# A change to a kernel

A Trainium2 kernel in raw Bass. Each change is traced through the code before it is run; then its result is given, and at the end why.

## The inputs

From the reference program:

~~~python
D_MODEL = 1024
BATCH = 1
SEQ = 512
DEPTH = 2
RMS_EPS = 1e-6
LN_EPS = 1e-5
NEG_INF = -1e30
NSA_HEADS = 8
NSA_KV_HEADS = 2
NSA_GROUP = NSA_HEADS // NSA_KV_HEADS
HEAD_DIM = 64
CMP_BLOCK = 32
CMP_STRIDE = 16
CMP_HIDDEN = 256
SEL_BLOCK = 64
SEL_TOPK = 16
WINDOW = 512
Q_BLOCK = 64
FORCE_BONUS = 1e4
SSM_HEADS = 8
SSM_HEAD_DIM = 64
SSM_D_INNER = SSM_HEADS * SSM_HEAD_DIM
SSM_GROUPS = 2
SSM_STATE = 128
SSM_CONV = 4
SSM_CHUNK = 128
SSM_BC_DIM = SSM_GROUPS * SSM_STATE
SSM_CONV_DIM = SSM_D_INNER + 2 * SSM_BC_DIM
GMLP_WIDTH = 2 * D_MODEL
GMLP_GROUPS = 8
GMLP_GROUP_DIM = GMLP_WIDTH // GMLP_GROUPS
GMLP_CHUNK = 128
FFN_HIDDEN = -(-8 * D_MODEL // (3 * 256)) * 256
NSA_Q_DIM = NSA_HEADS * HEAD_DIM
NSA_KV_DIM = NSA_KV_HEADS * HEAD_DIM
NSA_GATE_DIM = 3 * NSA_HEADS
EVEN_SPLITS = (NSA_Q_DIM,) + (NSA_KV_DIM,) * 6 + (NSA_GATE_DIM, SSM_D_INNER, SSM_CONV_DIM, SSM_HEADS)
EVEN_SPLIT_POINTS = [int(v) for v in np.cumsum(EVEN_SPLITS)[:-1]]
def setup_inputs(seed: int = 0) -> dict:
    key = jax.random.key(seed)
    k = jax.random.split(key, 24)
    ne, no = (DEPTH + 1) // 2, DEPTH // 2
    f32 = jnp.float32
    def normal(kk, shape, scale):
        return scale * jax.random.normal(kk, shape, f32)
    dt0 = jnp.exp(jax.random.uniform(k[12], (ne, SSM_HEADS), f32, math.log(1e-3), math.log(1e-1)))
    return {
        'x': normal(k[0], (BATCH, SEQ, D_MODEL), 1.0),
        'norm_gains': 1.0 + normal(k[1], (DEPTH, 4, D_MODEL), 0.05),
        'ffn_w_gate': normal(k[2], (DEPTH, D_MODEL, FFN_HIDDEN), D_MODEL ** -0.5),
        'ffn_w_up': normal(k[3], (DEPTH, D_MODEL, FFN_HIDDEN), D_MODEL ** -0.5),
        'ffn_w_down': normal(k[4], (DEPTH, FFN_HIDDEN, D_MODEL), FFN_HIDDEN ** -0.5),
        'ev_w_in': normal(k[5], (ne, D_MODEL, EVEN_IN_DIM), D_MODEL ** -0.5),
        'ev_w_out': normal(k[6], (ne, EVEN_MIX_DIM, D_MODEL), EVEN_MIX_DIM ** -0.5),
        'nsa_cmp_pe': normal(k[7], (ne, 2, CMP_BLOCK, HEAD_DIM), 0.1),
        'nsa_cmp_w1': normal(k[8], (ne, 2, CMP_BLOCK * HEAD_DIM, CMP_HIDDEN), (CMP_BLOCK * HEAD_DIM) ** -0.5),
        'nsa_cmp_w2': normal(k[9], (ne, 2, CMP_HIDDEN, HEAD_DIM), CMP_HIDDEN ** -0.5),
        'ssm_conv_w': normal(k[10], (ne, SSM_CONV, SSM_CONV_DIM), SSM_CONV ** -0.5),
        'ssm_conv_b': normal(k[11], (ne, SSM_CONV_DIM), 0.02),
        'ssm_dt_bias': dt0 + jnp.log(-jnp.expm1(-dt0)),
        'ssm_a_log': jnp.log(jax.random.uniform(k[13], (ne, SSM_HEADS), f32, 1.0, 16.0)),
        'ssm_d': 1.0 + normal(k[14], (ne, SSM_HEADS), 0.1),
        'ssm_norm_w': 1.0 + normal(k[15], (ne, SSM_D_INNER), 0.05),
        'od_w_in': normal(k[16], (no, D_MODEL, 2 * GMLP_WIDTH), D_MODEL ** -0.5),
        'od_ln_w': 1.0 + normal(k[17], (no, GMLP_WIDTH), 0.05),
        'od_ln_b': normal(k[18], (no, GMLP_WIDTH), 0.02),
        'od_w_s': normal(k[19], (no, GMLP_GROUPS, GMLP_CHUNK, GMLP_CHUNK), GMLP_CHUNK ** -0.5),
        'od_b_s': 1.0 + normal(k[20], (no, GMLP_GROUPS, GMLP_CHUNK), 0.05),
        'od_w_out': normal(k[21], (no, GMLP_WIDTH, D_MODEL), GMLP_WIDTH ** -0.5),
    }
def setup_inputs(seed=0):
    import zlib
    import numpy as np
    out = dict(_drawn_inputs(seed))
    spreads = {}
    factors = {}
    for name, (base, spread) in spreads.items():
        noise = np.random.default_rng([zlib.crc32(name.encode()), seed]).standard_normal(out[name].shape)
        drawn = base * np.exp(spread * noise) if base else spread * noise
        out[name] = jnp.asarray(drawn.astype(out[name].dtype))
    for name, factor in factors.items():
        out[name] = (out[name] * factor).astype(out[name].dtype)
    return out
~~~

## The kernel

This version passes the check below. Parts that the changes do not touch are left out, as marked.

~~~python
import numpy as np
D_MODEL = 1024
SEQ = 512
RMS_EPS, LN_EPS = 1e-6, 1e-5
HEADS, GROUPS, HEAD_DIM = 8, 2, 64
CMP_BLOCK, CMP_STRIDE, CMP_HIDDEN = 32, 16, 256
N_CMP = (SEQ - CMP_BLOCK) // CMP_STRIDE + 1
SSM_INNER, SSM_STATE, CONV_TAPS = 512, 128, 4
WIDTH = 2 * D_MODEL
FFN = 2816
P = 128
KT = D_MODEL // P
TT = SEQ // P
FT = FFN // P
WT = WIDTH // P
SLOTS = 4
UNIT = 1024
TAIL = 4
U_VV = 0
U_XBC = U_VV + 3
U_C = U_XBC + 8
U_Z = U_C + 2
U_KS = U_Z + 4
U_Q = U_KS + 2
U_OUT0 = U_Q + 4
U_GU0 = U_OUT0 + KT
U_DN0 = U_GU0 + 2 * FT
U_V = U_DN0 + FT
U_U = U_V + WT
# ... lines 30 to 32 left out
U_END = U_DN1 + FT
ROWS_END = (U_GU0, U_V, U_GU1, U_END)
C_Q, C_KC, C_VC, C_KS, C_VS, C_KW, C_VW, C_GATE, C_Z, C_XBC, C_DT = (
    0, 512, 640, 768, 896, 1024, 1152, 1280, 1304, 1816, 2840)
N_GATE = 3 * HEADS
VV = 256 + N_GATE + HEADS
COLS0 = 32 + 8 + 4 + 64
MASKED = 1e33
C_PAD = N_CMP + N_CMP % 2
FLOOR = 1e29
def build(nc, x, gains, stream, cols, w1, w2, dt_bias, a_log, d_skip, w_s, b_s, out):
# ... lines 44 to 47 left out
    ALU = mybir.AluOpType
    ACT = mybir.ActivationFunctionType
    AX = mybir.AxisListType
    ds = bass.ds
    base = [16512 // 4]
    def at(name, shape, dt=f32, where=None):
        size = int(np.prod(shape[1:])) * (2 if dt is bf16 else 4)
        if where is None:
            where = base[0]
            base[0] += -(-size // 32) * 8
            assert base[0] * 4 <= 229344, (name, base[0] * 4)
        return nc.alloc_sbuf_tensor_at(name, list(shape), dt, offset=where * 4)
# ... lines 60 to 79 left out
    ARENA = FT * SEQ * 2
# ... lines 81 to 83 left out
    def inner(name, shape, dt=f32, where=None):
        w = a[0] if where is None else where
        t = at(name, shape, dt, where=w)
        if where is None:
            a[0] += -(-int(np.prod(shape[1:])) // 8) * 8
            assert a[0] <= arena + ARENA, (name, a[0] - arena - ARENA)
        return t
    q_even = inner("q_even", [P, 4, SEQ], f32r)
# ... lines 92 to 101 left out
    q_odd = inner("q_odd", [P, 4, SEQ], f32r, where=xbc_at)
# ... lines 103 to 110 left out
    BN = inner("BN", [P, TT, 256], where=late); late += 1024
# ... lines 112 to 153 left out
    with ctx:
        ps = ctx.enter_context(nc.psum_tensor("ps", [P, 8, 512], f32))
        def sem(name):
            return ctx.enter_context(nc.semaphore(name))
        raw_loaded = [sem(f"raw_loaded{i}") for i in range(SLOTS)]
        hi_done, lo_done, unit_used = sem("hi_done"), sem("lo_done"), sem("unit_used")
# ... lines 160 to 172 left out
        q_lo, k1_hi, k1_lo = sem("q_lo"), sem("k1_hi"), sem("k1_lo")
        q_out, ka_out, kd_out, c_out, v_out = sem("q_out"), sem("ka_out"), sem("kd_out"), sem("c_out"), sem("v_out")
# ... lines 175 to 184 left out
        ysq_done, yr_done, yn_done, y_tr, mixs_hi, mixs_lo = (
            sem("ysq_done"), sem("yr_done"), sem("yn_done"), sem("y_tr"), sem("mixs_hi"), sem("mixs_lo"))
# ... lines 187 to 197 left out
        PAIRS = HEADS // 2
        def transposed_bank(k, t):
            return 2 * (TT - 1 - t) if k == 0 else 2 * t
        @block.sync
        def _(sp):
            def load(u, i=0):
                s = u % SLOTS
                if u >= SLOTS:
                    sp.wait_ge(lo_done, 4 * (u // 4 + i) + s - 3)
                src = stream[ds(4 * i + u, 1), :, :].rearrange("a p n -> (a p) n")
                sp.dma_start(raw[:, s, :], src).then_inc(raw_loaded[s], 16)
            def loads(u0, u1):
                turns = (u1 - u0) // 4
                if turns > 1:
                    with sp.Fori(0, turns) as i:
                        for j in range(4):
                            load(u0 + j, i)
                    u0 += 4 * turns
                for u in range(u0, u1):
                    load(u)
            def gain(dst, layer, k, signal):
                sp.dma_start(dst[:], gains[layer, k:k + 1, :].broadcast_to([P, D_MODEL])).then_inc(signal, 16)
# ... lines 220 to 267 left out
        def _(act):
            def split_hi(u, i=0):
                s = u % SLOTS
                n = 4 * (u // 4 + i) + s
                act.wait_ge(raw_loaded[s], 16 * (u // 4 + i) + 16)
                if u >= SLOTS:
                    act.wait_ge(unit_used, n - 3)
                nc.scalar.activation(whi[:, s, :], raw[:, s, :], ACT.Copy).then_inc(hi_done, 1)
            junk_writer = []
            def junk_free(sem_, count):
                if junk_writer:
                    act.wait_ge(*junk_writer.pop())
                junk_writer.append((sem_, count))
            def post_square(m, t):
                n = 4 * m + t
                if t < TT - 1:
                    act.wait_ge(rows_done, 3 * m + t + 1)
                else:
                    act.wait_ge(unit_used, ROWS_END[m])
                junk_free(postsq_done, n + 1)
                nc.scalar.activation(junk[:], ps[:, 2 * t:2 * t + 2, :].rearrange("p b n -> p (b n)"), ACT.Square,
                                     accum_out=stat[:, 0, n:n + 1]).then_inc(postsq_done, 1)
            def pre_square(k, t):
                n = 4 * k + t
                if k == 0:
                    act.wait_ge(x_loaded[t], 16)
                else:
                    act.wait_ge(h_ready, n - 3)
                junk_free(presq_done, n + 1)
                nc.scalar.activation(junk[:], h[:, t, :], ACT.Square,
                                     accum_out=stat[:, 1, n:n + 1]).then_inc(presq_done, 1)
            def pre_hi(k, t):
                n = 4 * k + t
                act.wait_ge(transposed, n + 1)
                b0 = transposed_bank(k, t)
                nc.scalar.activation(yhi[:, :, t * P:t * P + P],
                                     ps[:, b0:b0 + 2, :].rearrange("p b (k n) -> p (b k) n", n=P),
                                     ACT.Copy).then_inc(yhi_done, 1)
# ... lines 306 to 335 left out
            for u in range(2, 4):
                split_hi(u)
            for u in range(4, 7):
                split_hi(u)
            act.wait_ge(unit_used, U_VV + 3)
            nc.scalar.activation(gates[:], ps[:, 4:8, 256:256 + N_GATE], ACT.Exp, scale=-1.0).then_inc(gate_exp, 1)
            act.wait_ge(dt_in, 1)
            nc.scalar.activation(sm[:, 2, :], sm[:, 1, :], ACT.Exp).then_inc(sp_exp, 1)
            nc.scalar.activation(sm[:, 3, 0:8], small["alog"][:], ACT.Exp).then_inc(a_exp, 1)
            act.wait_ge(dt_w, 1)
            nc.scalar.activation(sm[:, 5, :], sm[:, 4, :], ACT.Ln).then_inc(sp_ln, 1)
            split_hi(7)
            act.wait_ge(cums_done, 2)
            nc.scalar.activation(sm[:, 9, :], ps[:, 4, 0:32], ACT.Exp).then_inc(ssm_exp, 1)
            nc.scalar.activation(sm[:, 10, :], ps[:, 4, 32:64], ACT.Exp).then_inc(ssm_exp, 1)
            act.wait_ge(dst_in, 1)
            nc.scalar.activation(sm[:, 11, :], sm[:, 12, :], ACT.Exp).then_inc(ssm_exp, 1)
            split_hi(8)
            for j in range(8):
                act.wait_ge(conv_done, j + 1)
                nc.scalar.activation(xbcT[:, j, :], tmp[:, j % 2, :], ACT.Silu).then_inc(xbc_ready, 1)
                split_hi(9 + j)
            for j in range(2):
                act.wait_ge(unit_used, U_C + j + 1)
                nc.scalar.copy(cT[:, j, :], ps[:, j, :]).then_inc(c_out, 1)
            for u in range(17, 21):
                split_hi(u)
            for t in range(TT):
                if t == 0:
# ... lines 365 to 369 left out
            for j in range(2):
                act.wait_ge(unit_used, U_KS + j + 1)
                for e in range(2):
                    nc.scalar.copy(kh0[64 * e:64 * e + 64, j, :], ps[0:64, 2 + j, :]).then_inc(ka_out, 1)
                split_hi(21 + j)
            for c in range(TT):
                act.wait_ge(xb_tr, c + 1)
                nc.scalar.copy(xN[:, c, :], ps[:, c % 2, :]).then_inc(xn_out, 1)
            def y_square(c):
                for g in range(2):
                    act.wait_ge(y_gated, 2 * c + 1)
                    junk_free(ysq_done, 2 * c + g + 1)
                    nc.scalar.activation(junk[:, 0:256], zN[:, c, 256 * g:256 * g + 256], ACT.Square,
                                         accum_out=stat[:, 2, 2 * c + g:2 * c + g + 1]).then_inc(ysq_done, 1)
            for c in range(TT):
                act.wait_ge(ssm_seg, c + 1)
                if c:
                    act.wait_ge(m_done, 2 * c)
                for hd in range(HEADS):
                    nc.scalar.activation(dec[:, hd, :], ps[:, hd // 4, (hd % 4) * P:(hd % 4) * P + P], ACT.Exp,
                                         bias=sm[:, 8, 8 * c + hd:8 * c + hd + 1]).then_inc(dec_done, 1)
                act.wait_ge(unit_used, U_Q + c + 1)
                nc.scalar.mul(q_even[0:64, c, :], ps[0:64, 6 + c % 2, :], -HEAD_DIM ** -0.5).then_inc(q_out, 1)
                nc.scalar.mul(q_odd[64:128, c, :], ps[64:128, 6 + c % 2, :], -HEAD_DIM ** -0.5).then_inc(q_out, 1)
                split_hi(23 + c)
                if c:
                    y_square(c - 1)
            y_square(3)
            widths = [(3, 0), (2, 512), (0, 896), (1, 1024)]
            def exps(j):
                b = j % 2
                for idx, (qt, off) in enumerate(widths):
                    act.wait_ge(biased, 4 * j + idx + 1)
                    w = (qt + 1) * P
                    nc.scalar.activation(prob[:, b, off:off + w], prob[:, b, off:off + w], ACT.Exp,
                                         bias=att[:, b, qt:qt + 1], scale=-1.0,
                                         accum_out=att[:, 2 + b, qt:qt + 1]).then_inc(exp_done, 1)
                if j % 2 == 0:
                    act.wait_ge(cbiased, j // 2 + 1)
                    for qt in range(TT):
                        nc.scalar.activation(pc[:, qt, :], pc[:, qt, :], ACT.Exp, bias=att[:, 4, qt:qt + 1],
                                             scale=-1.0, accum_out=att[:, 5, qt:qt + 1]).then_inc(cexp_done, 1)
            exps(0)
            for j in range(4):
                act.wait_ge(y_tr, 1)
                nc.scalar.activation(yhi[:, 4 + j, :], ps[:, 3 + j, :], ACT.Identity,
                                     scale=small["nw"][:, j:j + 1]).then_inc(mixs_hi, 1)
            nc.scalar.copy(kh1[:], ksD[:, :, 1, :]).then_inc(k1_hi, 1)
            for j in range(2 * HEADS):
                if j % 4 == 1 and j > 1:
                    act.wait_ge(pv_done, j - 1)
                    nc.scalar.copy(yhi[:, j // 4 - 1, :], ps[:, 7, :]).then_inc(mixa_hi, 1)
                if j + 1 < 2 * HEADS:
                    exps(j + 1)
                act.wait_ge(p_tr, j + 1)
                if j >= 2:
                    act.wait_ge(pv_done, j - 1)
                nc.scalar.copy(probT[:, j % 2, 0:512], ps[:, 3, :]).then_inc(pt_act, 1)
# ... lines 428 to 430 left out
            for r in range(4):
                split_hi(U_OUT0 + 4 + r)
            boundary(0, U_GU0)
            def ffn(layer, u_gu, u_dn):
                f_base = FT * layer
                def tile(i, e, first):
# ... lines 437 to 442 left out
                    nc.scalar.activation(tmp[:, e, :], ps[:, 2 * e, :], ACT.Silu).then_inc(silu_done, 1)
                    split_hi(u + 4, i)
                    act.wait_ge(mult_done, f_base + f + 1)
                    nc.scalar.copy(hidhi[:, f, :] if first else hidhi[:, ds(f, 1), :].rearrange("p a n -> p (a n)"),
                                   tmp[:, 2 + e, :]).then_inc(hidhi_done, 1)
                    split_hi(u + 5, i)
                for e in range(2):
                    tile(0, e, True)
# ... lines 451 to 453 left out
                for r in range(2):
                    split_hi(u_dn + 4 + r)
                with act.Fori(0, 3) as i:
                    for j in range(4):
                        split_hi(u_dn + 6 + j, i)
                for r in range(18, FT):
                    split_hi(u_dn + r)
            ffn(0, U_GU0, U_DN0)
            boundary(1, U_V)
            for qr in range(4):
                for j in range(3):
                    if qr == 0 and j == 2:
                        act.wait_ge(ws_tr, 1)
                        nc.scalar.copy(wsT[:].rearrange("p g t -> p (g t)"),
# ... lines 468 to 492 left out
        def _(pool):
            steps = [0]
            def step(ins):
                steps[0] += 1
                ins.then_inc(pool_step, 1)
                pool.wait_ge(pool_step, steps[0])
            def rstd(dst, src, scale, eps, done):
                step(nc.gpsimd.tensor_scalar(src, src, scale, eps, ALU.mult, ALU.add))
                n = src.shape[-1]
                nc.gpsimd.tensor_tensor(dst, src, half[:, 0:n], ALU.pow).then_inc(done, 1)
            def norms(k, done_sem, row, signal, t):
                n = 4 * k + t
                pool.wait_ge(done_sem, n + 1)
                c = slice(n % 16, n % 16 + 1)
                rstd(rst_t[:, row, c], stat[:, row, c], 1.0 / D_MODEL, RMS_EPS, signal)
# ... lines 508 to 538 left out
            def boundary(m):
                for t in range(TT):
                    norms(m, postsq_done, 0, postrstd_done, t)
                    if m < 3:
                        norms(m + 1, presq_done, 1, prerstd_done, t)
            def stage(kt, slot, hi, lo, u_prev, i):
                pool.wait_ge(unit_used, 4 * (u_prev // 4 + i) + u_prev % 4 + 1)
                nc.gpsimd.tensor_copy(yhi[:, slot, :], hi[:, ds(kt, 1), :].rearrange("p a n -> p (a n)")).then_inc(staged, 1)
                nc.gpsimd.tensor_copy(ylo[:, slot, :], lo[:, ds(kt, 1), :].rearrange("p a n -> p (a n)")).then_inc(staged, 1)
            def ffn_stage(layer, u_dn):
                pool.wait_ge(hidlo_done, FT * (layer + 1))
                with pool.Fori(0, 4) as i:
                    for j in range(4):
                        stage(4 * i + 2 + j, j % 2, hidhi, hidlo, u_dn + j, i)
# ... lines 553 to 569 left out
        def _(dve):
            V = nc.vector
            steps = [0]
            def step(ins):
                steps[0] += 1
                ins.then_inc(dve_step, 1)
                dve.wait_ge(dve_step, steps[0])
            def split_lo(u, i=0):
                s = u % SLOTS
                dve.wait_ge(hi_done, 4 * (u // 4 + i) + s + 1)
                V.tensor_tensor(wlo[:, s, :], raw[:, s, :], whi[:, s, :].bitcast(f32), ALU.subtract).then_inc(lo_done, 1)
            def post_residual(m, t):
                n = 4 * m + t
                dve.wait_ge(postrstd_done, n + 1)
                if t == 0:
                    dve.wait_ge(gain_post_loaded, 16 * (m + 1))
                y = ps[:, 2 * t:2 * t + 2, :].rearrange("p b n -> p (b n)")
                V.scalar_tensor_tensor(y, y, rst_t[:, 0, n:n + 1], gain_post[:], ALU.mult,
                                       ALU.mult).then_inc(scaled_done, 1)
                dve.wait_ge(scaled_done, n + 1)
                V.tensor_tensor(h[:, t, :], h[:, t, :], y, ALU.add).then_inc(h_ready, 1)
            def pre_scale(k, t):
                n = 4 * k + t
                dve.wait_ge(prerstd_done, n + 1)
                if t == 0:
                    dve.wait_ge(gain_pre_loaded, 16 * (k + 1))
                if n >= 2:
                    dve.wait_ge(transposed, n - 1)
                V.scalar_tensor_tensor(hn[:, n % 2, :], h[:, t, :], rst_t[:, 1, n:n + 1], gain_pre[:], ALU.mult,
                                       ALU.mult).then_inc(hn_done, 1)
            def pre_lo(k, t):
                n = 4 * k + t
                dve.wait_ge(yhi_done, n + 1)
                sl = slice(t * P, t * P + P)
                b0 = transposed_bank(k, t)
                V.tensor_tensor(ylo[:, :, sl], ps[:, b0:b0 + 2, :].rearrange("p b (k n) -> p (b k) n", n=P),
                                yhi[:, :, sl].bitcast(f32), ALU.subtract).then_inc(ylo_done, 1)
            def boundary(m, u_next):
                if m == 3:
# ... lines 609 to 643 left out
            def smv(k):
                return sm[:, k, :].rearrange("p (t n) -> p t n", t=TT)
            def rowbc(ap):
                return ap.unsqueeze(1).broadcast_to([P, TT, HEADS])
# ... lines 648 to 676 left out
            for j in range(8):
# ... lines 678 to 682 left out
                for lag in (1, 2, 3):
# ... lines 684 to 687 left out
                    else:
                        ins.then_inc(conv_done, 1)
                split_lo(9 + j)
            dve.wait_ge(c_out, 2)
            dve.wait_ge(cmp_loaded, 16 * 3)
# ... lines 693 to 702 left out
            for u in range(17, 21):
                split_lo(u)
            def keys_out(kind):
                dve.wait_ge(unit_used, U_KS + kind + 1)
                for e in range(2):
                    V.tensor_copy(ksD[64 * e:64 * e + 64, kind, 1, :], ps[64:128, 2 + kind, :]).then_inc(kd_out, 1)
                dve.wait_ge(ka_out, 2 * kind + 2)
                for e in range(2):
                    V.tensor_tensor(klo[64 * e:64 * e + 64, kind, 0, :], ps[0:64, 2 + kind, :],
                                    kh0[0:64, kind, :].bitcast(f32), ALU.subtract).then_inc(kd_out, 1)
            keys_out(0)
            split_lo(21)
            dve.wait_ge(cmp_kv, 1)
            kc = ps[:, 1, 0:2 * N_CMP].rearrange("p (g c) -> p g c", g=GROUPS)
            step(V.tensor_copy(kch[:, :, 0:N_CMP], kc))
            V.tensor_tensor(kcl[:, :, 0:N_CMP], kc, kch[:, :, 0:N_CMP].bitcast(f32), ALU.subtract)
            dve.wait_ge(consts_made, 1)
            for part in (kch, kcl):
                one = ones[:, 0:GROUPS].unsqueeze(2)
                V.tensor_tensor(part[:, :, N_CMP:C_PAD], one, one, ALU.subtract)
            V.tensor_copy(vcb[0:N_CMP].rearrange("p g d -> p (g d)"), ps[0:N_CMP, 1, 128:256]).then_inc(cmp_out, 1)
            keys_out(1)
            split_lo(22)
            for c in range(TT):
                dve.wait_ge(xb_tr, c + 1)
                V.tensor_copy(BN[:, c, :], ps[:, 2 + c % 2, 0:256]).then_inc(bn_out, 1)
            dve.wait_ge(ssm_exp, 3)
            step(V.memset(prev[:], 0.0))
            def heads3(ap):
                return ap.rearrange("p (h d) -> p h d", h=HEADS)
            def colbc(k, c):
                return sm[:, k, 8 * c:8 * c + 8].unsqueeze(2).broadcast_to([P, HEADS, HEAD_DIM])
            def y_norm(c):
                for g in range(2):
                    dve.wait_ge(yr_done, 2 * c + g + 1)
                    seg = zN[:, c, 256 * g:256 * g + 256]
                    V.tensor_scalar(seg, seg, rst_t[:, 2, 2 * c + g:2 * c + g + 1], None, ALU.mult).then_inc(yn_done, 1)
            for c in range(TT):
                if c == 0:
                    dve.wait_ge(xn_out, TT)
                if c:
                    dve.wait_ge(ssm_mm, c)
                step(V.tensor_tensor(heads3(xdt[:]), heads3(xN[:, c, :]), colbc(7, c), ALU.mult))
                V.tensor_tensor(heads3(xdd[:]), heads3(xdt[:]), colbc(11, c), ALU.mult).then_inc(xd_done, 1)
                dve.wait_ge(dec_done, 8 * (c + 1))
                for g in range(2):
                    cb = ps[:, 2, P * g:P * g + P].unsqueeze(1).broadcast_to([P, 4, P])
                    V.tensor_tensor(Mt[:, 4 * g:4 * g + 4, :], dec[:, 4 * g:4 * g + 4, :], cb,
                                    ALU.mult).then_inc(m_done, 1)
                scale = -HEAD_DIM ** -0.5
                dve.wait_ge(q_out, 2 * c + 2)
                V.scalar_tensor_tensor(q_even[64:128, c, :], ps[0:64, 6 + c % 2, :], scale,
                                       q_even[0:64, c, :].bitcast(f32), ALU.mult, ALU.subtract).then_inc(q_lo, 1)
                V.scalar_tensor_tensor(q_odd[0:64, c, :], ps[64:128, 6 + c % 2, :], scale,
                                       q_odd[64:128, c, :].bitcast(f32), ALU.mult, ALU.subtract).then_inc(q_lo, 1)
                split_lo(23 + c)
                t1, t2 = tmp[:, 0, :], tmp[:, 1, :]
                step(V.tensor_tensor(heads3(t2), heads3(xN[:, c, :]),
                                     small["dsk"][:].unsqueeze(2).broadcast_to([P, HEADS, HEAD_DIM]), ALU.mult))
                dve.wait_ge(ssm_mm, c + 1)
                step(V.tensor_tensor(heads3(t1), heads3(ps[:, 4, :]), colbc(9, c), ALU.mult))
                step(V.tensor_tensor(t1, t1, ps[:, 3, :], ALU.add))
                step(V.tensor_tensor(t1, t1, t2, ALU.add))
                if c == 0:
                    dve.wait_ge(z_ready, TT)
# ... lines 768 to 776 left out
            def add_bias(j):
                hd, b = j // 2, j % 2
                dve.wait_ge(qk_done, j + 1)
                if j == 0:
                    dve.wait_ge(bias_done, HEADS + 1)
                if j >= 2:
                    dve.wait_ge(p_tr, j - 1)
                for qt, off in widths:
                    bk, c0 = where[qt]
                    w = (qt + 1) * P
                    V.tensor_tensor_reduce(out=prob[:, b, off:off + w], in0=ps[:, bk, c0:c0 + w],
                                           in1=bias[:, hd, SEQ - w:SEQ], scale=1.0, scalar=3e38, op0=ALU.add,
                                           op1=ALU.min, accum_out=att[:, b, qt:qt + 1]).then_inc(biased, 1)
                if b == 0:
                    sc = ps[:, 2, 256:256 + TT * C_PAD].rearrange("p (t c) -> p t c", t=TT)[:, :, 0:N_CMP]
                    step(V.scalar_tensor_tensor(pc[:], dcmp[:], 2.0 ** -(hd + 1), sc, ALU.mult, ALU.add))
                    step(V.tensor_reduce(out=att[:, 4, 0:4], in_=pc[:], op=ALU.min, axis=AX.X))
                    V.tensor_scalar(att[:, 4, 0:4], att[:, 4, 0:4], FLOOR, None, ALU.min).then_inc(cbiased, 1)
            def pair_lo(pr):
                dve.wait_ge(mixa_hi, pr + 1)
                V.tensor_tensor(ylo[:, pr, :], ps[:, 7, :], yhi[:, pr, :].bitcast(f32),
                                ALU.subtract).then_inc(mixa_lo, 1)
            gT = gates[:].rearrange("p t n -> p n t")
            add_bias(0)
            y_norm(TT - 1)
            def ssm_lo():
                for j in range(4):
                    dve.wait_ge(mixs_hi, j + 1)
                    V.scalar_tensor_tensor(ylo[:, 4 + j, :], ps[:, 3 + j, :], small["nw"][:, j:j + 1],
                                           yhi[:, 4 + j, :].bitcast(f32), ALU.mult, ALU.subtract).then_inc(mixs_lo, 1)
            for j in range(2 * HEADS):
                hd, b = j // 2, j % 2
# ... lines 809 to 815 left out
                if b == 0:
                    dve.wait_ge(cexp_done, 4 * (hd + 1))
                    step(V.tensor_scalar(att[:, 7, 0:4], att[:, 5, 0:4], 1e-30, None, ALU.max))
                    step(V.reciprocal(att[:, 7, 0:4], att[:, 7, 0:4]))
                    step(V.tensor_tensor(att[:, 7, 0:4], att[:, 7, 0:4], gT[:, 3 * hd, :], ALU.mult))
                    V.tensor_tensor(pc[:], pc[:], att[:, 7, 0:4].unsqueeze(2).broadcast_to([P, TT, N_CMP]),
                                    ALU.mult)
                V.tensor_copy(att[:, 6, 4:5], att[:, 6, 0:1]).then_inc(scaled, 1)
                if j == 0:
                    ssm_lo()
                if j == 1:
                    dve.wait_ge(k1_hi, 1)
                    V.tensor_tensor(klo[:, :, 1, :], ksD[:, :, 1, :], kh1[:].bitcast(f32),
                                    ALU.subtract).then_inc(k1_lo, 1)
                if j % 4 == 1 and j > 1:
                    pair_lo(j // 4 - 1)
                if j + 1 < 2 * HEADS:
                    if b == 1:
                        dve.wait_ge(p_tr, j)
                    add_bias(j + 1)
                dve.wait_ge(p_tr, j + 1)
                if j >= 2:
                    dve.wait_ge(pv_done, j - 1)
                V.tensor_copy(probT[:, b, 512:1024], ps[:, 4, :]).then_inc(pt_dve, 1)
                if b == 0:
                    V.tensor_copy(pcT[0:N_CMP, :], ps[0:N_CMP, 6, :]).then_inc(pt_dve, 1)
            pair_lo(PAIRS - 1)
            for r in range(4):
                split_lo(U_OUT0 + 4 + r)
            boundary(0, U_GU0)
            def ffn(layer, u_gu, u_dn):
                f_base = FT * layer
                def tile(i, e, first):
# ... lines 849 to 854 left out
                    V.tensor_tensor(tmp[:, 2 + e, :], tmp[:, e, :], ps[:, 2 * e + 1, :], ALU.mult).then_inc(mult_done, 1)
                    split_lo(u + 4, i)
                    dve.wait_ge(hidhi_done, f_base + f + 1)
                    row = lambda tl: tl[:, f, :] if first else tl[:, ds(f, 1), :].rearrange("p a n -> p (a n)")
                    V.tensor_tensor(row(hidlo), tmp[:, 2 + e, :], row(hidhi).bitcast(f32),
                                    ALU.subtract).then_inc(hidlo_done, 1)
                    split_lo(u + 5, i)
                for e in range(2):
                    tile(0, e, True)
# ... lines 864 to 866 left out
                for r in range(2):
                    split_lo(u_dn + 4 + r)
                with dve.Fori(0, 3) as i:
                    for j in range(4):
                        split_lo(u_dn + 6 + j, i)
                for r in range(18, FT):
                    split_lo(u_dn + r)
            ffn(0, U_GU0, U_DN0)
            boundary(1, U_V)
            for qr in range(4):
                for j in range(3):
                    split_lo(U_V + 4 * qr + 4 + j)
                if qr == 0:
                    dve.wait_ge(rowsum_done, 1)
# ... lines 881 to 908 left out
            for j in range(WT):
# ... lines 910 to 915 left out
                V.tensor_tensor(glo[:, j, :], tmp[:, 2 + j % 2, :], ghi[:, j, :].bitcast(f32),
                                ALU.subtract).then_inc(glo_done, 1)
            for r in range(4, WT):
                split_lo(U_OUT1 + r)
# ... lines 920 to 923 left out
        def _(pe):
            T = nc.tensor
            def ready(u, i=0):
                pe.wait_ge(lo_done, 4 * (u // 4 + i) + u % 4 + 1)
            def col_unit(u, bank, i=0):
                s = u % SLOTS
                ready(u, i)
                for k in range(KT):
                    hi, lo = whi[:, s, k * P:k * P + P], wlo[:, s, k * P:k * P + P]
                    T.matmul(ps[:, bank, :], hi, yhi[:, k, :], start=(k == 0), stop=False)
                    T.matmul(ps[:, bank, :], hi, ylo[:, k, :], start=False, stop=False)
                    last = T.matmul(ps[:, bank, :], lo, yhi[:, k, :], start=False, stop=(k == KT - 1))
                return last
            def row_products(s, t, hi, lo, first, last_k):
                for hf in range(2):
                    o = ps[:, 2 * t + hf, :]
                    c = slice(512 * hf, 512 * hf + 512)
                    T.matmul(o, hi[:, t * P:t * P + P], whi[:, s, c], start=first, stop=False)
                    T.matmul(o, hi[:, t * P:t * P + P], wlo[:, s, c], start=False, stop=False)
                    last = T.matmul(o, lo[:, t * P:t * P + P], whi[:, s, c], start=False, stop=last_k)
                return last
            def opening(k, u, half):
                pe.wait_ge(ylo_done, 4 * k + 2)
                ready(u)
                half(0, 0)
                pre_transpose(k, TT - 1)
                ready(u + 1)
                half(1, 0)
                pe.wait_ge(ylo_done, 4 * k + 4)
                half(0, 1).then_inc(unit_used, 1)
                half(1, 1).then_inc(unit_used, 1)
            def col_half(u, bank, side):
                s = u % SLOTS
                c = slice(256 * side, 256 * side + 256)
                for k in range(KT):
                    hi, lo = whi[:, s, k * P:k * P + P], wlo[:, s, k * P:k * P + P]
                    T.matmul(ps[:, bank, c], hi, yhi[:, k, c], start=(k == 0), stop=False)
                    T.matmul(ps[:, bank, c], hi, ylo[:, k, c], start=False, stop=False)
                    last = T.matmul(ps[:, bank, c], lo, yhi[:, k, c], start=False, stop=(k == KT - 1))
                return last
# ... lines 964 to 995 left out
            def pre_transpose(k, t):
                n = 4 * k + t
                pe.wait_ge(hn_done, n + 1)
                b0 = transposed_bank(k, t)
                for kk in range(KT):
                    last = T.transpose(ps[:, b0 + kk // 4, (kk % 4) * P:(kk % 4) * P + P],
                                       hn[:, n % 2, kk * P:kk * P + P], ident[:])
                last.then_inc(transposed, 1)
# ... lines 1004 to 1006 left out
            def wide(u, k0, k1, width, out, tiles=range(TT)):
                ready(u)
                s = u % SLOTS
                for t in tiles:
                    for kk in range(k0, k1):
                        c = slice((kk - k0) * width, (kk - k0 + 1) * width)
                        yh, yl = yhi[:, kk, t * P:t * P + P], ylo[:, kk, t * P:t * P + P]
                        T.matmul(out(t), yh, whi[:, s, c], start=(kk == 0), stop=False)
                        T.matmul(out(t), yh, wlo[:, s, c], start=False, stop=False)
                        last = T.matmul(out(t), yl, whi[:, s, c], start=False, stop=(kk == KT - 1))
                return last
            def vv_unit(r, tiles=range(TT)):
                return wide(U_VV + r, 3 * r, min(3 * r + 3, KT), VV, lambda t: ps[:, 4 + t, 0:VV], tiles)
            opening(0, U_VV, lambda j, side: vv_unit(j, range(2 * side, 2 * side + 2)))
            vv_unit(2).then_inc(unit_used, 1)
            for j in range(8):
                if j >= 4:
                    pe.wait_ge(conv_done, j - 3)
                col_unit(U_XBC + j, j % 4).then_inc(unit_used, 1)
                if j == 1:
                    pe.wait_ge(da_done, 1)
# ... lines 1028 to 1031 left out
            for j in range(2):
                pe.wait_ge(conv_done, 5 + j)
                col_unit(U_C + j, j).then_inc(unit_used, 1)
            pe.wait_ge(dst_in, 1)
            pe.wait_ge(ssm_exp, 2)
# ... lines 1037 to 1047 left out
            pe.wait_ge(conv_done, 7)
            col_unit(U_KS, 2).then_inc(unit_used, 1)
            pe.wait_ge(c_out, 2)
            pe.wait_ge(cmp_silu, 1)
# ... lines 1052 to 1061 left out
            pe.wait_ge(conv_done, 8)
            col_unit(U_KS + 1, 3).then_inc(unit_used, 1)
            pe.wait_ge(xbc_ready, 8)
            pe.wait_ge(cmp_out, 1)
# ... lines 1066 to 1093 left out
                last.then_inc(ssm_seg, 1)
            pe.wait_ge(xn_out, TT)
            pe.wait_ge(bn_out, TT)
            pe.wait_ge(consts_made, 4)
            segments(0)
            for c in range(TT):
                tok = slice(c * P, c * P + P)
                if c == 0:
                    pe.wait_ge(z_ready, 4)
                elif c >= 2:
                    pe.wait_ge(q_lo, 2 * c - 2)
                col_unit(U_Q + c, 6 + c % 2).then_inc(unit_used, 1)
                pe.wait_ge(xd_done, c + 1)
                if c:
                    pe.wait_ge(y_gated, 2 * c)
                for g in range(2):
                    T.matmul(ps[:, 4, 256 * g:256 * g + 256], xbcT[:, 6 + g, tok], prev[:, 256 * g:256 * g + 256],
                             start=True, stop=True)
                    if c < TT - 1:
                        T.matmul(ps[:, 5, 256 * g:256 * g + 256], BN[:, c, P * g:P * g + P],
                                 xdd[:, 256 * g:256 * g + 256], start=True, stop=True)
# ... lines 1115 to 1123 left out
            p_off = dict(widths)
            tr = {0: (3, 0, 0), 1: (4, 0, 512), 3: (4, 384, 896), 2: (5, 0, 1024)}
            def scores(j):
                hd, kind = j // 2, j % 2
                e, g = hd % 2, hd // 4
                q = (q_odd if e else q_even)[:, hd // 2, :]
                key_parts = ((kh1 if g else kh0)[:, kind, :], klo[:, kind, g, :])
                if j == HEADS:
                    pe.wait_ge(k1_lo, 1)
                if j:
                    pe.wait_ge(biased, 4 * j)
                    pe.wait_ge(cbiased, (j + 1) // 2)
                for qt, _ in widths:
                    bk, c0 = where[qt]
                    w = (qt + 1) * P
                    for part, keys in enumerate(key_parts):
                        last = T.matmul(ps[:, bk, c0:c0 + w], q[:, qt * P:qt * P + P], keys[:, 0:w],
                                        start=(part == 0), stop=(part == 1))
                if kind == 0:
                    for qt in range(TT):
                        for part, keys in enumerate((kch[:, g, :], kcl[:, g, :])):
                            last = T.matmul(ps[:, 2, 256 + C_PAD * qt:256 + C_PAD * (qt + 1)],
                                            q[:, qt * P:qt * P + P], keys, start=(part == 0), stop=(part == 1))
                last.then_inc(qk_done, 1)
            def values(j):
                hd, b = j // 2, j % 2
                e, g = hd % 2, hd // 4
                pe.wait_ge(pt_act, 2 * (j + 1))
                pe.wait_ge(pt_dve, (3 * (j + 1) + 1) // 2)
                if j % 4 == 0 and j:
                    pe.wait_ge(mixa_lo, j // 4)
                o = slice(64 * e, 64 * e + 64)
                for kt in (range(TT) if b == 0 else reversed(range(TT))):
                    c0 = tr[kt][2]
                    w = SEQ - kt * P
                    last = T.matmul(ps[o, 7, kt * P:SEQ], vN[:, kt, P * b + 64 * g:P * b + 64 * g + 64],
                                    probT[:, b, c0:c0 + w], start=(kt == 0 and b == 0), stop=(kt == 0 and b == 1))
                if b == 0:
                    last = T.matmul(ps[o, 7, :], vcb[0:N_CMP, g, :], pcT[0:N_CMP, :], start=False, stop=False)
                last.then_inc(pv_done, 1)
            pe.wait_ge(cmp_out, 1)
            pe.wait_ge(dec_done, 8 * TT)
            pe.wait_ge(m_done, 2 * TT)
            pe.wait_ge(q_lo, 8)
            scores(0)
            scores(1)
            pe.wait_ge(yn_done, 8)
            for j in range(4):
                for c in range(TT):
                    last = T.transpose(ps[:, 3 + j, c * P:c * P + P], zN[:, c, j * P:j * P + P], ident[:])
            last.then_inc(y_tr, 1)
            for j in range(2 * HEADS):
                hd, b = j // 2, j % 2
                if 1 <= j < 2 * HEADS - 1:
                    scores(j + 1)
                if j == 0:
                    pe.wait_ge(mixs_lo, 4)
                if j:
                    pe.wait_ge(pt_act, 2 * j)
                    pe.wait_ge(pt_dve, (3 * j + 1) // 2)
                for idx, (qt, _) in enumerate(widths):
# ... lines 1185 to 1197 left out
            pe.wait_ge(mixa_lo, PAIRS)
            rows(0, U_OUT0, KT, yhi, ylo, 4)
            def ffn(layer, k, m, u_gu, u_dn):
                f_base = FT * layer
                def tile(i, e, first):
                    u = u_gu + 2 * e
                    if not first:
                        pe.wait_ge(mult_done, f_base + 2 * i + e - 1)
                    col_unit(u, 2 * e, i).then_inc(unit_used, 1)
                    col_unit(u + 1, 2 * e + 1, i).then_inc(unit_used, 1)
                opening(k, u_gu, lambda j, side: col_half(u_gu + j, j, side))
                tile(0, 1, True)
# ... lines 1210 to 1216 left out
            def v_unit(qr, j, tiles):
# ... lines 1218 to 1220 left out
                for t in tiles:
                    if qr >= 2 and j == 0:
                        pe.wait_ge(vgelu_done, 4 * (qr - 2) + t + 1)
                    bank = 4 * (qr % 2) + t
# ... lines 1225 to 1255 left out
            for j in range(2):
                col_unit(U_U + j, j).then_inc(unit_used, 1)
            pe.wait_ge(vnorm_done, 4)
            for j in range(WT):
# ... lines 1260 to 1265 left out
            for j in range(2, WT):
                pe.wait_ge(ugelu_done, j - 1)
                col_unit(U_U + j, j % 2).then_inc(unit_used, 1)
            pe.wait_ge(mixed_done, WT)
            pe.wait_ge(glo_done, 4)
# ... lines 1271 to 1273 left out
def column_units(w):
    n = w.shape[1] // P
    return w.reshape(KT, P, n, P).transpose(2, 1, 0, 3).reshape(n, P, UNIT)
def row_units(w):
    return w.reshape(-1, P, UNIT)
def wide_units(w, c0, width):
    k = UNIT // width
    return w[:, c0:c0 + width].reshape(KT // k, k, P, width).transpose(0, 2, 1, 3).reshape(KT // k, P, UNIT)
def kernel(x, norm_gains, ffn_w_gate, ffn_w_up, ffn_w_down, ev_w_in, ev_w_out, nsa_cmp_pe, nsa_cmp_w1, nsa_cmp_w2,
# ... lines 1283 to 1287 left out
    def ffn_units(layer):
        gu = np.stack([column_units(ffn_w_gate[layer]), column_units(ffn_w_up[layer])], axis=1)
        return [gu.reshape(2 * FT, P, UNIT), row_units(ffn_w_down[layer])]
# ... lines 1291 to 1294 left out
    def columns(*firsts):
        return column_units(np.concatenate([w_in[:, c:c + P] for c in firsts], axis=1))
# ... lines 1297 to 1310 left out
    for name, v in (("x", x), ("gains", norm_gains), ("stream", stream), ("cols", cols),
# ... lines 1312 to 1314 left out
        args.append(nc.dram_tensor("in_" + name, v.shape, mybir.dt.float32, kind="ExternalInput").ap())
    out = nc.dram_tensor("out_h", (1, SEQ, D_MODEL), mybir.dt.float32, kind="ExternalOutput").ap()
# ... lines 1317 to 1320 left out
~~~

## The check

Each version is built for the chip and then run in the instruction-level simulator with its race detector on. The run must end, and the outputs must be finite and agree with the reference within bounds. A version can fail by a data race, a semaphore race, a deadlock, NaN or inf, wrong values, a read of memory that it has not written, or a refusal by the build. The simulator fills memory that was never written with NaN and refuses most reads of bytes that still belong to an earlier tile. The race detector takes semaphore waits and drains, with what follows from them, as order. Queue order serves between TensorE's matmuls and transposes, except in the row-tile case below; on another engine it does not order a compute instruction's write after an earlier compute instruction's read, whatever the distance. It also counts as data races, when nothing orders them, two engines on one PSUM bank and 32-partition quadrant, reads included; two matmuls from different row tiles of one tiling mode into one bank and quadrant; and two Pool instructions in which different Q7 cores both read or both write the same 16 partitions, the cores being counted from each operand's start partition. A wait on an engine's compute instruction covers its earlier compute instructions. Most reads of SBUF or PSUM bytes last written under another tensor's name are refused, padding included.

## Change 1, to the kernel above

~~~diff
--- before.py
+++ after.py
@@ -381,6 +381,10 @@
                     junk_free(ysq_done, 2 * c + g + 1)
                     nc.scalar.activation(junk[:, 0:256], zN[:, c, 256 * g:256 * g + 256], ACT.Square,
                                          accum_out=stat[:, 2, 2 * c + g:2 * c + g + 1]).then_inc(ysq_done, 1)
+            def q_hi(c):
+                act.wait_ge(unit_used, U_Q + c + 1)
+                nc.scalar.mul(q_even[0:64, c, :], ps[0:64, 6 + c % 2, :], -HEAD_DIM ** -0.5).then_inc(q_out, 1)
+                nc.scalar.mul(q_odd[64:128, c, :], ps[64:128, 6 + c % 2, :], -HEAD_DIM ** -0.5).then_inc(q_out, 1)
             for c in range(TT):
                 act.wait_ge(ssm_seg, c + 1)
                 if c:
@@ -388,10 +392,9 @@
                 for hd in range(HEADS):
                     nc.scalar.activation(dec[:, hd, :], ps[:, hd // 4, (hd % 4) * P:(hd % 4) * P + P], ACT.Exp,
                                          bias=sm[:, 8, 8 * c + hd:8 * c + hd + 1]).then_inc(dec_done, 1)
-                act.wait_ge(unit_used, U_Q + c + 1)
-                nc.scalar.mul(q_even[0:64, c, :], ps[0:64, 6 + c % 2, :], -HEAD_DIM ** -0.5).then_inc(q_out, 1)
-                nc.scalar.mul(q_odd[64:128, c, :], ps[64:128, 6 + c % 2, :], -HEAD_DIM ** -0.5).then_inc(q_out, 1)
-                split_hi(23 + c)
+                if c < TT - 1:
+                    q_hi(c)
+                    split_hi(U_OUT0 + c)
                 if c:
                     y_square(c - 1)
             y_square(3)
@@ -410,11 +413,13 @@
                         nc.scalar.activation(pc[:, qt, :], pc[:, qt, :], ACT.Exp, bias=att[:, 4, qt:qt + 1],
                                              scale=-1.0, accum_out=att[:, 5, qt:qt + 1]).then_inc(cexp_done, 1)
             exps(0)
+            q_hi(TT - 1)
             for j in range(4):
                 act.wait_ge(y_tr, 1)
                 nc.scalar.activation(yhi[:, 4 + j, :], ps[:, 3 + j, :], ACT.Identity,
                                      scale=small["nw"][:, j:j + 1]).then_inc(mixs_hi, 1)
             nc.scalar.copy(kh1[:], ksD[:, :, 1, :]).then_inc(k1_hi, 1)
+            split_hi(U_OUT0 + TT - 1)
             for j in range(2 * HEADS):
                 if j % 4 == 1 and j > 1:
                     act.wait_ge(pv_done, j - 1)
@@ -732,6 +737,13 @@
                 return ap.rearrange("p (h d) -> p h d", h=HEADS)
             def colbc(k, c):
                 return sm[:, k, 8 * c:8 * c + 8].unsqueeze(2).broadcast_to([P, HEADS, HEAD_DIM])
+            def q_low(c):
+                scale = -HEAD_DIM ** -0.5
+                dve.wait_ge(q_out, 2 * c + 2)
+                V.scalar_tensor_tensor(q_even[64:128, c, :], ps[0:64, 6 + c % 2, :], scale,
+                                       q_even[0:64, c, :].bitcast(f32), ALU.mult, ALU.subtract).then_inc(q_lo, 1)
+                V.scalar_tensor_tensor(q_odd[0:64, c, :], ps[64:128, 6 + c % 2, :], scale,
+                                       q_odd[64:128, c, :].bitcast(f32), ALU.mult, ALU.subtract).then_inc(q_lo, 1)
             def y_norm(c):
                 for g in range(2):
                     dve.wait_ge(yr_done, 2 * c + g + 1)
@@ -749,13 +761,9 @@
                     cb = ps[:, 2, P * g:P * g + P].unsqueeze(1).broadcast_to([P, 4, P])
                     V.tensor_tensor(Mt[:, 4 * g:4 * g + 4, :], dec[:, 4 * g:4 * g + 4, :], cb,
                                     ALU.mult).then_inc(m_done, 1)
-                scale = -HEAD_DIM ** -0.5
-                dve.wait_ge(q_out, 2 * c + 2)
-                V.scalar_tensor_tensor(q_even[64:128, c, :], ps[0:64, 6 + c % 2, :], scale,
-                                       q_even[0:64, c, :].bitcast(f32), ALU.mult, ALU.subtract).then_inc(q_lo, 1)
-                V.scalar_tensor_tensor(q_odd[0:64, c, :], ps[64:128, 6 + c % 2, :], scale,
-                                       q_odd[64:128, c, :].bitcast(f32), ALU.mult, ALU.subtract).then_inc(q_lo, 1)
-                split_lo(23 + c)
+                if c < TT - 1:
+                    q_low(c)
+                    split_lo(U_OUT0 + c)
                 t1, t2 = tmp[:, 0, :], tmp[:, 1, :]
                 step(V.tensor_tensor(heads3(t2), heads3(xN[:, c, :]),
                                      small["dsk"][:].unsqueeze(2).broadcast_to([P, HEADS, HEAD_DIM]), ALU.mult))
@@ -822,7 +830,10 @@
                                     ALU.mult)
                 V.tensor_copy(att[:, 6, 4:5], att[:, 6, 0:1]).then_inc(scaled, 1)
                 if j == 0:
+                    q_low(TT - 1)
                     ssm_lo()
+                if j == 1:
+                    split_lo(U_OUT0 + TT - 1)
                 if j == 1:
                     dve.wait_ge(k1_hi, 1)
                     V.tensor_tensor(klo[:, :, 1, :], ksD[:, :, 1, :], kh1[:].bitcast(f32),
@@ -1100,9 +1111,10 @@
                 tok = slice(c * P, c * P + P)
                 if c == 0:
                     pe.wait_ge(z_ready, 4)
-                elif c >= 2:
-                    pe.wait_ge(q_lo, 2 * c - 2)
-                col_unit(U_Q + c, 6 + c % 2).then_inc(unit_used, 1)
+                elif c == 2:
+                    pe.wait_ge(q_lo, 2)
+                if c < TT - 1:
+                    col_unit(U_Q + c, 6 + c % 2).then_inc(unit_used, 1)
                 pe.wait_ge(xd_done, c + 1)
                 if c:
                     pe.wait_ge(y_gated, 2 * c)
@@ -1130,6 +1142,8 @@
                 key_parts = ((kh1 if g else kh0)[:, kind, :], klo[:, kind, g, :])
                 if j == HEADS:
                     pe.wait_ge(k1_lo, 1)
+                if j == 12:
+                    pe.wait_ge(q_lo, 8)
                 if j:
                     pe.wait_ge(biased, 4 * j)
                     pe.wait_ge(cbiased, (j + 1) // 2)
@@ -1150,7 +1164,9 @@
                 e, g = hd % 2, hd // 4
                 pe.wait_ge(pt_act, 2 * (j + 1))
                 pe.wait_ge(pt_dve, (3 * (j + 1) + 1) // 2)
-                if j % 4 == 0 and j:
+                if j == 0:
+                    pe.wait_ge(q_lo, 8)
+                elif j % 4 == 0:
                     pe.wait_ge(mixa_lo, j // 4)
                 o = slice(64 * e, 64 * e + 64)
                 for kt in (range(TT) if b == 0 else reversed(range(TT))):
@@ -1164,14 +1180,15 @@
             pe.wait_ge(cmp_out, 1)
             pe.wait_ge(dec_done, 8 * TT)
             pe.wait_ge(m_done, 2 * TT)
-            pe.wait_ge(q_lo, 8)
+            pe.wait_ge(q_lo, 6)
             scores(0)
-            scores(1)
+            col_unit(U_Q + TT - 1, 7).then_inc(unit_used, 1)
             pe.wait_ge(yn_done, 8)
             for j in range(4):
                 for c in range(TT):
                     last = T.transpose(ps[:, 3 + j, c * P:c * P + P], zN[:, c, j * P:j * P + P], ident[:])
             last.then_inc(y_tr, 1)
+            scores(1)
             for j in range(2 * HEADS):
                 hd, b = j // 2, j % 2
                 if 1 <= j < 2 * HEADS - 1:
~~~

### Trace

1. Hunks in order.
- ACT: new `q_hi(c)`, body unchanged (`unit_used`, `q_out`, banks 6/7, `q_even`, `q_odd`).
- ACT loop: `q_hi` and `split_hi(U_OUT0 + c)` only for c<3.
- ACT: `q_hi(3)` after `exps(0)`; `split_hi(U_OUT0 + 3)` after the `kh1` copy.
- DVE: new `q_low(c)` (`q_out`, `q_lo`).
- DVE loop: `q_low` and `split_lo(U_OUT0 + c)` only for c<3.
- DVE attention loop: `q_low(3)` at j=0, `split_lo(U_OUT0 + 3)` at j=1.
- PE loop: `col_unit(U_Q + c)` for c<3; the `q_lo` wait kept for c=2 only.
- `scores`: `q_lo` ≥ 8 at j=12.
- `values`: `q_lo` ≥ 8 at j=0.
- PE: wait lowered to `q_lo` ≥ 6; `col_unit(U_Q + 3, 7)` after `scores(0)`; `scores(1)` moved behind the `zN` transposes.

2. Unit numbers. U_XBC=3, U_C=11, U_Z=13, U_KS=17, U_Q=19, U_OUT0=23. So `U_OUT0 + c` equals the old `23 + c`. The order of increments on `hi_done`, `lo_done` and `unit_used` is still 23, 24, 25, 26 and 19, 20, 21, 22. Each of `q_out` and `q_lo` still counts two per c in order 0..3, from one engine.

3. Can the deferred unit 22 start? `ready(22)` waits `lo_done` ≥ 23, given by `split_lo(22)` before the DVE c loop. Slot 22%4 = 2 is next written by `split_hi(26)`, which waits `unit_used` ≥ 23, the count after unit 22. The raw load of unit 26 waits `lo_done` ≥ 23, already met. In the c loop `split_hi(23..25)` wait `unit_used` ≥ 20, 21, 22, given by units 19, 20, 21 at c=0,1,2. Slot use holds.

4. Bank 7 before unit 22. The earlier reader is `q_low(1)`. The removed wait at c=3 was `q_lo` ≥ 4; the new `pe.wait_ge(q_lo, 6)` precedes `col_unit(U_Q + TT - 1, 7)` and covers it. `q_low` waits `q_out`, so the ACT reads are covered too. Bank 6 at c=2 keeps `q_lo` ≥ 2.

5. Bank 7 after unit 22. ACT `q_hi(3)` waits `unit_used` ≥ 23; DVE `q_low(3)` waits `q_out` ≥ 8; `values(0)` writes `ps[o, 7, ...]` only after `q_lo` ≥ 8. ACT's later read of bank 7 at j=5 waits `pv_done` ≥ 4. The chain is complete.

6. Is `yhi` overwritten while unit 22 reads it? `col_unit` reads `yhi[:, k, :]`, `ylo[:, k, :]` for k=0..7. ACT writes `yhi[:, 4 + j, :]` after `y_tr` ≥ 1 and, earlier in its queue, the `unit_used` ≥ 23 wait in `q_hi(3)`. DVE `ssm_lo` writes `ylo[:, 4 + j]` after `mixs_hi`. `yhi[:, 0..3]` is written after `pv_done`. All follow unit 22.

7. Queries read by `scores`. j=0..11 use hd//2 = 0..2, covered by `q_lo` ≥ 6; j=12..15 use index 3, covered by `q_lo` ≥ 8. `q_odd` lies at `xbc_at`; the late write to `q_odd[:, 3]` follows `unit_used` ≥ 23, a PE instruction after all of the c loop's matmuls, so it comes no earlier than before.

8. The dropped cover of `q_lo` ≥ 8 before `scores(0)`. The old wait placed DVE's work up to `q_low(3)` before PE. Bank 2 reads of `cb` at c=3 are covered by `m_done` ≥ 8, banks 0/1 reads of `dec` by `dec_done` ≥ 32; both waits stay. The dictionary `where` is left out; the printed lines show bank 2 in use for scores and banks 3..6 for transposes. The old wait did not cover the c=3 reads of banks 3 and 4, which follow `q_low` in the loop, so nothing is lost there. The transposes still wait `yn_done` ≥ 8.

9. Cycle check at the start. PE order: `scores(0)`, unit 22, wait `yn_done` 8, transposes, `scores(1)` (waits `biased` ≥ 4, `cbiased` ≥ 1). DVE order: `add_bias(0)` (needs `qk_done` 1), `y_norm(3)` (needs `yr_done` 8, from GpSimd after ACT's `y_square(3)`, which precedes `exps(0)`), so `yn_done` reaches 8. ACT: `exps(0)` needs `biased` 4 and `cbiased` 1, then `q_hi(3)` needs unit 22, which needs nothing new. Then `y_tr`. DVE j=0 needs `cexp_done` 4, then `q_low(3)` needs `q_out` 8, then `ssm_lo` needs `mixs_hi`, then `add_bias(1)` needs `qk_done` 2, given by `scores(1)`, whose waits are met by `add_bias(0)`. No loop forms.

10. Cycle check around unit 26. ACT `split_hi(26)` sits before the j loop and needs only `raw_loaded[2]` and `unit_used` 23. The SP block is partly left out; its order of loads is unchanged, and load 26 depends on `lo_done` 23. `lo_done` 27 now arrives at DVE j=1; load 30 waits for it (4·7+2−3 = 27), and `split_hi(27..30)` come after the attention loop. `split_lo(26)` waits `hi_done` 27, given before ACT's j loop. It writes `wlo[:, 2]`, read by unit 22: ordered through `hi_done` 27 ← `unit_used` 23. PE at j=0 waits `mixs_lo` 4, from `ssm_lo`; `values(0)` waits `q_lo` 8, issued earlier on DVE than `pt_dve`. At j=1 PE `scores(2)` waits `biased` 8, from `add_bias(1)` at DVE j=0. Each wait has a producer that does not depend on it.

11. New PSUM overlaps. The Trainium skill, page "PSUM — Partial Sum Buffer", states that two engines on one bank and quadrant collide, reads included. While ACT and DVE read bank 7, PE transposes write banks 3..6 and `scores(1)` writes the score banks. If `where` named bank 7, the passing `values` accumulation there across j would be overwritten by `scores(j + 1)`, so bank 7 is not a score bank. `scores(1)` against ACT's reads of banks 3..6 for `mixs_hi`: in the passing order `scores(0..1)` run while DVE's c=3 still reads banks 3 and 4, and later transposes use 3..6 per `tr`, so the score banks are 0..2; widths 512+384+256+128 plus 128 compressed columns at 256 in bank 2 fit three banks. `scores(1)` overwrites them after `biased` 4 and `cbiased` 1. DVE `add_bias(0)` reads bank 2 while unit 22 writes bank 7: different banks.

12. Neighbours of moved instructions. ACT `q_hi(3)` writes `q_even[0:64, 3]`, `q_odd[64:128, 3]`; its neighbours write `pc`, `att`, `yhi`. DVE `q_low(3)` follows the `att[:, 6]` copy, with no shared bytes; it has one PSUM input and one SBUF input. `kh1` is written where it was; whether it aliases a tensor used by unit 22 is not printed, but the copy follows the `unit_used` 23 wait. `start=True` on unit 22 clears bits in bank 7 only, and `values(0)` starts its own group there.

13. Weighing. No unordered access, ambiguous wait or cycle follows from the printed lines. The riskiest new access is `values(0)` writing bank 7 while the deferred query is still read there; `pe.wait_ge(q_lo, 8)` at j == 0 closes it. Remaining doubt lies in unprinted aliases and `where`. The forecast is a pass.

Verdict before the run: it passes the check (chance of passing: 80 in 100).

### Result

The version passed the check.

## Why change 1 passed

A near version failed with a data race:

~~~text
RaceCondition: Single-core race (core 0)
READ(yhi_50) without proper synchronization with prior op WRITE(yhi_50) which is Activation instruction #119, but this READ is only synchronized with Activation instructions through #110.
Prior Instruction I-667 : ACT Activation wait:S[y_tr]>=1 out=[dt.float32r@yhi_50_set+2048:[[4096, 128], [1, 512]]] in=[dt.float32@ps_set+1536:[[4096, 128], [1, 512]], 0, dt.float32@c_cols_89_set+40:[[108, 128], [1, 1]], 0] func=ActivationFunctionType.Identity  update:S[mixs_hi]++1
[cut]
~~~

From that version to this one:

~~~diff
--- before.py
+++ after.py
@@ -414,4 +414,5 @@
                                              scale=-1.0, accum_out=att[:, 5, qt:qt + 1]).then_inc(cexp_done, 1)
             exps(0)
+            q_hi(TT - 1)
             for j in range(4):
                 act.wait_ge(y_tr, 1)
@@ -419,5 +420,4 @@
                                      scale=small["nw"][:, j:j + 1]).then_inc(mixs_hi, 1)
             nc.scalar.copy(kh1[:], ksD[:, :, 1, :]).then_inc(k1_hi, 1)
-            q_hi(TT - 1)
             split_hi(U_OUT0 + TT - 1)
             for j in range(2 * HEADS):
@@ -831,4 +831,5 @@
                 V.tensor_copy(att[:, 6, 4:5], att[:, 6, 0:1]).then_inc(scaled, 1)
                 if j == 0:
+                    q_low(TT - 1)
                     ssm_lo()
                 if j == 1:
@@ -844,6 +845,4 @@
                         dve.wait_ge(p_tr, j)
                     add_bias(j + 1)
-                if j == 0:
-                    q_low(TT - 1)
                 dve.wait_ge(p_tr, j + 1)
                 if j >= 2:
@@ -1184,4 +1183,5 @@
             pe.wait_ge(q_lo, 6)
             scores(0)
+            col_unit(U_Q + TT - 1, 7).then_inc(unit_used, 1)
             pe.wait_ge(yn_done, 8)
             for j in range(4):
@@ -1190,5 +1190,4 @@
             last.then_inc(y_tr, 1)
             scores(1)
-            col_unit(U_Q + TT - 1, 7).then_inc(unit_used, 1)
             for j in range(2 * HEADS):
                 hd, b = j // 2, j % 2
~~~

The weakest place is `yhi`. The deferred `col_unit(U_Q + TT - 1, 7)` reads `yhi[:, k, :]` for k = 0..7. ACT reuses `yhi[:, 4 + j, :]` for the normalised SSM output once `y_tr` reaches 1.

In this version the unit is issued before the `zN` transposes, and `last.then_inc(y_tr, 1)` follows it in the TensorE queue. The check states that a wait on an engine's compute instruction covers its earlier compute instructions, so `act.wait_ge(y_tr, 1)` orders the overwrite after every read of the unit. `q_hi(TT - 1)` also stands ahead of those writes and waits `unit_used` ≥ 23 (U_Q + 3 + 1), the increment on the unit's last matmul. Either wait is enough.

The near version lacked both. It issued the unit after `y_tr` and `scores(1)`, and it placed `q_hi(TT - 1)` after the writes. The message names the write: I-667, waiting on `y_tr`, incrementing `mixs_hi`, at offset 2048 in a row of 4096, which is `yhi[:, 4, :]` (4 × 512). The reader is cut from the message. In the printed code the unit's two matmuls at k = 4 that read `yhi[:, 4, :]` are the only later reads of it with no wait on that write: `ssm_lo` waits `mixs_hi`, and `rows(0, U_OUT0, ...)` follows `pe.wait_ge(mixs_lo, 4)`. No semaphore ordered them against that write, so on a chip those matmuls could read SSM output in place of the layer input (not run). The rule comes from the code and the check.

The trace in hindsight. Step 6 decided it: it asked whether `yhi` is overwritten while unit 22 reads it, and closed the question with `y_tr` and the `unit_used` ≥ 23 wait. Step 5 closed bank 7. Step 11 has two false details. In the old order only `scores(0)` could run while DVE's c=3 still read banks 3 and 4, because `scores(1)` waits `biased` ≥ 4, which `add_bias(0)` gives after the c loop. And `tr` names banks 3 to 5 only; bank 6 appears in the `pcT` copy. Neither changes the step's conclusion. Steps 8 and 11 inferred the score banks from the left-out `where`, step 10 leaned on the partly left-out SP block, and step 12 on unprinted aliases of `kh1`. The pass settles those doubts for the simulator only. The last step ranked bank 7 as the riskiest access, while the near version broke at `yhi`.

To carry over. When a matmul unit is moved later, list the SBUF operands it reads as well as its PSUM bank, and find the next write to each. A writer on another engine must wait on that unit, on a later TensorE compute instruction or on a TensorE drain after it, directly or through another engine's wait.
